# A change to a kernel

A Trainium2 kernel in raw Bass. Each change is traced through the code before it is run; then its result is given, and at the end why.

## The inputs

From the reference program:

~~~python
D_MODEL = 1024
BATCH = 1
SEQ = 128
DEPTH = 1
DEC_BATCH = 1
DEC_SEQ = 512
PAST_LEN = 128
GRID_W = 64
SSD_EXPAND = 2
SSD_D_INNER = SSD_EXPAND * D_MODEL
SSD_HEADDIM = 64
SSD_HEADS = SSD_D_INNER // SSD_HEADDIM
SSD_GROUPS = 8
D_STATE = 128
CONV_W = 5
CHUNK = 128
XBC_DIM = SSD_D_INNER + 2 * SSD_GROUPS * D_STATE
N_HEADS = 16
N_KV_HEADS = 4
HEAD_DIM = D_MODEL // N_HEADS
Q_BLOCK = 128
ROPE_THETA = 10000.0
N_KEYS = 128
N_EXPERTS = N_KEYS * N_KEYS
PEER_HEADS = 8
PEER_TOPK = 16
PEER_DQ = 256
TOK_BLOCK = 128
EPS = 1e-6
IN_SIZES = (SSD_D_INNER, XBC_DIM, SSD_HEADS, SSD_HEADS, N_HEADS * HEAD_DIM,
            N_KV_HEADS * HEAD_DIM, N_KV_HEADS * HEAD_DIM, D_MODEL, D_MODEL)
IN_DIM = SSD_D_INNER + XBC_DIM + 2 * SSD_HEADS + N_HEADS * HEAD_DIM + 2 * N_KV_HEADS * HEAD_DIM + 2 * D_MODEL
kernel_name = "hybrid_ssd_gqa_peer_diffusion_step"
~~~

The reference program's inputs, by name, type and shape:

~~~text
x_prompt: float32 [1, 128, 1024]
x_sample: float32 [1, 512, 1024]
cache_k: float32 [1, 1, 128, 4, 64]
cache_v: float32 [1, 1, 128, 4, 64]
state_ssm_fwd: float32 [1, 1, 32, 64, 128]
state_ssm_bwd: float32 [1, 1, 32, 64, 128]
c: float32 [1, 1024]
c_ctx: float32 [1024]
w_ada: float32 [1, 1024, 6144]
b_ada: float32 [1, 6144]
norm1_w: float32 [1, 1024]
norm2_w: float32 [1, 1024]
w_in: float32 [1, 1024, 9792]
conv_w: float32 [1, 5, 4096]
conv_b: float32 [1, 4096]
a_log_f: float32 [1, 32]
a_log_b: float32 [1, 32]
dt_bias_f: float32 [1, 32]
dt_bias_b: float32 [1, 32]
d_skip: float32 [1, 32]
ssd_norm_w: float32 [1, 2048]
w_ssd_out: float32 [1, 2048, 1024]
q_norm_w: float32 [1, 64]
k_norm_w: float32 [1, 64]
w_attn_out: float32 [1, 1024, 1024]
w_o: float32 [1, 1024, 1024]
w_pq: float32 [1, 1024, 2048]
peer_keys: float32 [1, 8, 2, 128, 128]
peer_u: float32 [1, 16384, 1024]
peer_v: float32 [1, 16384, 1024]
final_norm_w: float32 [1024]
~~~

## The kernel

This version passes the check below. Parts that the changes do not touch are left out, as marked.

~~~python
from contextlib import ExitStack
import concourse.bass as bass
from concourse import mybir
F32 = mybir.dt.float32
F32R = mybir.dt.float32r
U32 = mybir.dt.uint32
BF16 = mybir.dt.bfloat16
ALU = mybir.AluOpType
ACT = mybir.ActivationFunctionType
AX = mybir.AxisListType
P = 128
D = 1024
KD = D // P
T = 640
NT = T // P
TH = T // 2
EPS = 1e-6
UC = 256
HEADS, HP, NS, GROUPS = 32, 64, 128, 8
HPG = HEADS // GROUPS
DI = HEADS * HP
NH, NKV, HD = 16, 4, 64
# ... lines 23 to 27 left out
TD = T - TS
# ... lines 29 to 31 left out
PAD = CW // 2
WC = P + PAD + 4 * P
# ... lines 34 to 36 left out
N_ZG = 16
# ... lines 38 to 50 left out
U_ZG = U_AT + N_AT
U_SO = U_ZG + N_ZG
# ... lines 53 to 60 left out
class Stream:
    def __init__(self, nc, K):
        self.nc, self.K = nc, K
    def load(self, sp, n, slot):
        K = self.K
# ... lines 66 to 69 left out
    def hi(self, act, n, slot, tensor_through=True):
        K = self.K
        act.wait_ge(K.w_loaded[slot], (n - slot + 2) * 8)
        if tensor_through:
            act.wait_ge(K.hilo_free, n + 1)
        self.nc.scalar.activation(K.whi[slot][:, :], K.raw[slot][:, :], ACT.Copy).then_inc(K.w_hi_done, 1)
    def lo(self, dve, n, slot):
        K = self.K
        dve.wait_ge(K.w_hi_done, n + 1)
        self.nc.vector.tensor_tensor(K.wlo[slot][:, :], K.raw[slot][:, :], K.whi[slot][:, :].bitcast(F32),
                                     ALU.subtract).then_inc(K.w_lo_done, 1)
    def ready(self, pe, n):
        pe.wait_ge(self.K.w_lo_done, n + 1)
def mm3(nc, out, lhs, rhs, first, last):
    (lh, ll), (rh, rl) = lhs, rhs
    nc.tensor.matmul(out, lh, rh, start=first, stop=False)
    nc.tensor.matmul(out, lh, rl, start=False, stop=False)
    return nc.tensor.matmul(out, ll, rh, start=False, stop=last)
def phase_modulate(nc, K, ctx):
    S = Stream(nc, K)
    sem = K.phase_semaphores(ctx)
    sb = lambda n, s, d=F32: ctx.enter_context(nc.sbuf_tensor(n, s, d))
# ... lines 92 to 98 left out
    ssq = sb("ssq", [P, NT])
# ... lines 100 to 115 left out
    sq_done = sem("m_sq"); ms_done = sem("m_ms"); rt_done = sem("m_rt"); rstd_done = sem("m_rstd")
    xn_done = sem("m_xn"); xT_done = sem("m_xT"); xT_ev = sem("m_xT_ev"); dt_mm = sem("m_dt_mm"); dt_ev = sem("m_dt_ev"); hf_done = sem("m_hf"); hhi_done = sem("m_hhi"); hlo_done = sem("m_hlo")
    dtw_in = sem("m_dtw_in"); dtw_hi = sem("m_dtw_hi"); dtw_lo = sem("m_dtw_lo")
    row_done = sem("m_row_done"); col_done = sem("m_col"); modc_done = sem("m_modc"); scale_done = sem("m_scale")
# ... lines 120 to 223 left out
    K.x_turned, K.ada_taken, K.steps_split, K.steps_moved, K.lows_done = xT_done, ada_used, dtw_lo, dt_ev, hlo_done
    K.steps_mm, K.masks_made = dt_mm, iota_done
    @block.tensor
    def _(pe):
# ... lines 228 to 260 left out
        wh, wl = (x[0][:, :].rearrange("p (k c) -> p k c", k=KD) for x in (K.whi, K.wlo))
# ... lines 262 to 273 left out
def phase_tokens(nc, K, ctx):
    S = Stream(nc, K)
    sem = K.phase_semaphores(ctx)
    sb = lambda n, s, d=F32: ctx.enter_context(nc.sbuf_tensor(n, s, d))
    PAIRS = N_TOK // 2
    QH, KH = 8, NKV
    PARTS = (3, 4, 2, 5)
    ps, ps_row = K.bank[0:NT], K.bank[NT]
# ... lines 282 to 295 left out
    ss = [sb(f"q_ss{i}", [P, QH]) for i in range(2)]
# ... lines 297 to 308 left out
    bc = lambda ap: ap.partition_broadcast(P).rearrange("p o h -> p (o h)")
# ... lines 310 to 454 left out
    def _(dve):
# ... lines 456 to 462 left out
        def normed(i, t):
# ... lines 464 to 496 left out
            for f, (j, op) in enumerate(((0, ALU.subtract), (1, ALU.add))):
                link(nc.vector.tensor_tensor(t1[:, 0:n], a, tab(0, j), ALU.mult))
                link(nc.vector.tensor_tensor(t2[:, 0:n], b, tab(1, 1 - j), ALU.mult))
                last = nc.vector.tensor_tensor(qo[:, :, :, f, :], t1[:, 0:n], t2[:, 0:n], op)
# ... lines 501 to 562 left out
    def _(pe):
        K.enter(pe)
        def rows(b):
            for j in range(4):
                pe.wait_ge(ada_in[j], 16 * (b + 1))
            for kd in range(KD):
                for j in range(4):
                    nc.tensor.matmul(ps_row[32 * j:32 * j + 2, b % 2 * UC:(b % 2 + 1) * UC], K.silu_c[:, kd, :],
                                     ada[j][:, kd * UC:(kd + 1) * UC], start=(kd == 0), stop=(kd == KD - 1))
            pe.drain().then_inc(ada_used, 1)
# ... lines 573 to 589 left out
        def first_piece():
# ... lines 591 to 593 left out
            wh, wl = (x[0][:, :].rearrange("p (k c) -> p k c", k=KD)[:, :, 0:P] for x in (K.whi, K.wlo))
# ... lines 595 to 598 left out
        def unit(u):
            i, s = u // 2, u % 2
            S.ready(pe, u)
            wh, wl = (x[s][:, :].rearrange("p (k c) -> p k c", k=KD) for x in (K.whi, K.wlo))
# ... lines 603 to 646 left out
def phase_attention(nc, K, ctx):
    S = Stream(nc, K)
    sem = K.phase_semaphores(ctx)
    sb = lambda n, s, d=F32: ctx.enter_context(nc.sbuf_tensor(n, s, d))
    SCALE = float(HD) ** -0.5
    STEPS = [(hp, qt) for hp in range(NH // 2) for qt in range(1, NT)]
# ... lines 653 to 702 left out
    def _(pe):
        def qk(j):
# ... lines 705 to 707 left out
            def score(e, at, n, q_tile, key):
                rows = slice(64 * e, 64 * e + 64)
# ... lines 710 to 730 left out
        def pv(i):
            hp, half = PARTS[i]
            kv = slice((hp // 2) * HD, (hp // 2 + 1) * HD)
            rows = [slice(64 * e, 64 * e + 64) for e in range(2)]
# ... lines 735 to 743 left out
        def piece(p):
# ... lines 745 to 750 left out
            wh, wl = (x[u % 2][:, :].rearrange("p (k c) -> p k c", k=KD) for x in (K.whi, K.wlo))
# ... lines 752 to 838 left out
        K.last_output = lambda dve: output(len(PARTS) - 1)
        K.last_convolution = last_convolution
# ... lines 841 to 891 left out
        K.last_silu = lambda act: silu(GROUPS - 1)
        K.leave(act)
    K.last_store, K.xc_out = (lambda sp: store_xc(sp, GROUPS - 1)), xc_out
    K.all_sums, K.outputs_copied = pv_done, oev
def phase_attn_out(nc, K, ctx):
    S = Stream(nc, K)
    sem = K.phase_semaphores(ctx)
    sb = lambda n, s, d=F32: ctx.enter_context(nc.sbuf_tensor(n, s, d))
    oT = [sb(f"g_oT{i}", [P, KD, T], F32R) for i in range(2)]
    yb = [sb(f"g_yb{i}", [P, 4, TH]) for i in range(2)]
    ps = [[ctx.enter_context(nc.psum_tensor(f"g_ps{s}{i}", [P, TH], F32)) for i in range(4)] for s in range(2)]
    oh_done = sem("g_oh"); ol_done = sem("g_ol"); mm_done = sem("g_mm"); ev_done = sem("g_ev")
    out_done = [sem("g_out0"), sem("g_out1")]
# ... lines 905 to 923 left out
    def _(pe):
        K.enter(pe)
        for i in range(N_AT):
# ... lines 927 to 930 left out
            wh, wl = (x[s][:, :].rearrange("p (k c) -> p k c", k=KD) for x in (K.whi, K.wlo))
# ... lines 932 to 976 left out
    K.yb_evicted, K.yb_out = ev_done, out_done
def phase_ssd(nc, K, ctx):
    S = Stream(nc, K)
    sem = K.phase_semaphores(ctx)
    sb = lambda n, s, d=F32: ctx.enter_context(nc.sbuf_tensor(n, s, d))
    pb = lambda n, s: ctx.enter_context(nc.psum_tensor(n, s, F32))
    XW = HPG * HP
    STEPS = GROUPS * NT
# ... lines 985 to 992 stand in the diff
    pv = [sb(f"s_pv{i}", [P, 4, 2, XW]) for i in range(2)]
    rT = sb("s_rT", [P, 2, 2, HPG, P], F32R)
    dAh = sb("s_dAh", [P, NT, 64], F32R)
    gtr, ltr = sb("s_gtr", [P, P], F32R), sb("s_ltr", [P, P], F32R)
    rTb_done = sem("s_rTb_done"); dA_hi, dA_lo, masks_r = sem("s_dA_hi"), sem("s_dA_lo"), sem("s_masks_r")
    stl = sb("s_stl", [P, P]); stu = sb("s_stu", [P, P])
    A = sb("s_A", [P, HPG, P]); B = sb("s_B", [P, HPG, P])
# ... lines 1000 to 1008 stand in the diff
    tr_mm, xb_done, xs_done, st_mm, st_done = sem("s_tr"), sem("s_xb_done"), sem("s_xs_done"), sem("s_stmm"), sem("s_st_done")
    pv_in = [sem("s_pv_in0"), sem("s_pv_in1")]
    pv_done, pv_step, s_out = sem("s_pv_done"), sem("s_pv_step"), sem("s_s_out")
    rT_done, T_mm, sc_mm, E_done, ml_done = sem("s_rT_done"), sem("s_T"), sem("s_sc"), sem("s_E_done"), sem("s_ml")
    A_done, B_done, PM, M_done = sem("s_A_done"), sem("s_B_done"), sem("s_PM"), sem("s_M_done")
# ... lines 1014 to 1019 stand in the diff
        return ap.unsqueeze(len(ap.shape)).to_broadcast(list(ap.shape) + [n])
    def decay(row, c, g):
        return K.decay[:, row, 4 * g + c * HEADS:4 * g + c * HEADS + HPG]
# ... lines 1023 to 1028 left out
    def pieces_of(q):
        return PIECES[pieces_by(q - 1):pieces_by(q)]
# ... lines 1031 to 1034 left out
    def ssd_steps(q):
        a = q if q < STEPS else None
        b = q - NT if NT <= q < NT + STEPS else None
        f = q - NT - 1 if NT + 1 <= q < NT + 1 + STEPS else None
        return a, b, f
    block = K.block
# ... lines 1041 to 1046 stand in the diff
                sp.wait_ge(tr_mm, NT * (g - 1))
            sp.dma_start(xx[g % 2][:, :, :].rearrange("p m t -> p (m t)"), K.xc_dram[g, :, 0:2 * WC]).then_inc(xx_in[g % 2], 16)
            if g >= 3:
                sp.wait_ge(y_mm, NT * (g - 2))
            sp.dma_start(bc[g % 3][:, :, :].rearrange("p m t -> p (m t)"), K.xc_dram[g, :, 2 * WC:4 * WC]).then_inc(bc_in[g % 3], 16)
        def load_states(g):
            if g >= 2:
                sp.wait_ge(y_mm, NT * (g - 1))
            sp.dma_start(pv[g % 2][:, 0, 0, :], K.state_f[:, 4 * g:4 * g + HPG, :].rearrange("p h d -> p (h d)")).then_inc(pv_in[g % 2], 16)
            sp.dma_start(pv[g % 2][:, 3, 1, :], K.state_b[:, 4 * g:4 * g + HPG, :].rearrange("p h d -> p (h d)")).then_inc(pv_in[g % 2], 16)
        def store_states(g):
            sp.wait_ge(st_done, NT * g + NT)
            sp.dma_start(K.out_new_sf[:, 4 * g:4 * g + HPG, :], heads(st[:, 0, 0, :])).then_inc(s_out, 16)
            sp.dma_start(K.out_new_sb[:, 4 * g:4 * g + HPG, :], heads(st[:, 0, 1, :])).then_inc(s_out, 16)
        def store_y(f):
            g, c = f // NT, f % NT
            sp.wait_ge(gz_done, f + 1)
            if g:
                sp.wait_ge(y_out[c], 16 * g)
            sp.dma_start(K.y_dram[c * P:(c + 1) * P, g * XW:(g + 1) * XW], zst[g % 2][:, c, :]).then_inc(y_out[c], 16)
        def store_piece(u, i):
            if u % 2 and i % 2:
                m = u // 2 * 2 + i // 2
                sp.wait_ge(g_copied, m + 1)
                sp.dma_start(K.gate_dram[m], gst[m % 2][:, :, :].rearrange("p a t -> p (a t)")).then_inc(g_out[m % 2], 16)
        load_group(0)
        load_states(0)
        load_group(1)
# ... lines 1075 to 1081 stand in the diff
                load_states(q // NT)
            if q % NT == 1 and 1 <= q // NT <= GROUPS:
                store_states(q // NT - 1)
            if q >= 1:
                for u, i in pieces_of(q - 1):
                    store_piece(u, i)
                f = ssd_steps(q - 1)[2]
                if f is not None:
                    store_y(f)
# ... lines 1091 to 1101 stand in the diff
        K.enter(pool)
        pool.wait_ge(par_in, 16)
# ... lines 1104 to 1113 left out
        def carry(g, n):
# ... lines 1115 to 1118 left out
            pool.wait_ge(st_done, NT * g + (ORDER.index(c) + 1))
            if n:
                pool.wait_ge(pv_done, 6 * g + n)
# ... lines 1122 to 1125 left out
            nc.gpsimd.tensor_tensor(v[:, to - 1, d, :], v[:, to - 1, d, :], st[:, c, d, :], ALU.add).then_inc(pv_done, 1)
# ... lines 1127 to 1157 left out
    def _(pe):
# ... lines 1159 to 1194 left out
        def outputs(f):
            g, c = f // NT, f % NT
            if f:
                pe.wait_ge(y_done, f)
            if c:
                if 4 * g + c > 1:
                    pe.wait_ge(t3_done, 4 * g + (c - 1))
                pe.wait_ge(pv_done, 6 * g + (c + 2))
                nc.tensor.matmul(ps_so[:, :, :], bc[g % 3][:, 1, c0(c):c0(c) + P], pv[g % 2][:, c - 1], start=True, stop=True)
            pe.wait_ge(M_done, f + 1)
            for h in range(HPG):
                mm = nc.tensor.matmul(ps_y[:, h * HP:(h + 1) * HP], M[f % 2][:, h, :], xb[g % 2][:, c, h * HP:(h + 1) * HP],
                                      start=True, stop=True)
            mm.then_inc(y_mm, 1)
        def piece(u, i):
# ... lines 1210 to 1212 left out
            wh, wl = (x[s][:, :].rearrange("p (k c) -> p k c", k=KD) for x in (K.whi, K.wlo))
            if s == 0:
                n, tc = u // 2 * NT + i, slice(i * P, (i + 1) * P)
# ... lines 1216 to 1222 stand in the diff
                m, half = i // 2, i % 2
                n = u // 2 * 2 + m
                if half == 0 and n:
                    pe.wait_ge(g_copied, n)
                cols = slice(m * P, (m + 1) * P)
                for k in range(4 * half, 4 * half + 4):
                    for lhs, rhs, first, last in ((wh, K.hT[0], k == 0, False), (wh, K.hT[1], False, False),
                                                  (wl, K.hT[0], False, k == KD - 1)):
                        for h in range(2):
                            mm = nc.tensor.matmul(ps_g[:, h, 0:TH], lhs[:, k, cols], rhs[:, k, h * TH:(h + 1) * TH],
# ... lines 1233 to 1239 stand in the diff
                between(b)
            if q == 0:
                pe.wait_ge(K.yb_evicted, 4 * (N_AT - 1))
            for u, i in todo[:split_point(todo)]:
# ... lines 1244 to 1246 left out
            if 1 <= q <= STEPS:
                states(q - 1)
            if f is not None:
                outputs(f)
            if a is not None:
# ... lines 1252 to 1257 stand in the diff
        K.enter(act)
        nc.scalar.activation(dAh[:, :, :], K.dtA[:, :, :], ACT.Copy).then_inc(dA_hi, 1)
        nc.scalar.activation(gtr[:, :], K.tri_gt[:, :], ACT.Copy).then_inc(masks_r, 1)
        nc.scalar.activation(ltr[:, :], K.tri_lt[:, :], ACT.Copy).then_inc(masks_r, 1)
        act.wait_ge(dA_lo, 1)
        def token_major(a):
            g, c = a // NT, ORDER[a % NT]
            act.wait_ge(tr_mm, a + 1)
            if a % NT == 0 and g >= 2:
                act.wait_ge(y_mm, NT * (g - 1))
                act.wait_ge(xd_done, NT * (g - 1))
            nc.scalar.activation(xb[g % 2][:, c, :], ps_tr, ACT.Copy).then_inc(xb_done, 1)
        def chunk_states(a):
            g, k = a // NT, a % NT
            act.wait_ge(st_mm, a + 1)
            if g and k == 0:
                act.wait_ge(pv_done, 6 * g - 5)
            if g and k == 1:
                act.wait_ge(pv_done, 6 * g)
            if g and k == 4:
                act.wait_ge(s_out, 32 * g)
            nc.scalar.activation(st[:, ORDER[k]], ps_st[:, :, :], ACT.Copy).then_inc(st_done, 1)
# ... lines 1280 to 1286 left out
        def exps(b):
            act.wait_ge(T_mm, b + 1)
            if b >= 2:
                act.wait_ge(y_mm, b - 1)
            nc.scalar.activation(M[b % 2][:, :, :], ps_T[:, :, :], ACT.Exp).then_inc(E_done, 1)
        def evacuate(u, i):
            if u % 2 == 0:
                n = u // 2 * NT + i
                act.wait_ge(z_mm, n + 1)
                z = zst[u // 2 % 2]
                if u >= 4:
# ... lines 1298 to 1304 stand in the diff
                    nc.scalar.activation(z[:, :, :], z[:, :, :], ACT.Silu).then_inc(z_silu, 1)
            elif i % 2:
                n = u // 2 * 2 + i // 2
                act.wait_ge(g_mm, n + 1)
                if n >= 2:
                    act.wait_ge(g_out[n % 2], 16 * (n // 2))
                nc.scalar.activation(gst[n % 2][:, :, :], ps_g[:, :, 0:TH], ACT.Copy).then_inc(g_copied, 1)
                if i == 3:
                    act.sem_inc(K.hilo_free, 1)
        def squares(f):
            g, c = f // NT, f % NT
            act.wait_ge(gz_done, f + 1)
# ... lines 1317 to 1325 stand in the diff
                    backward_rT(b + 1)
            for u, i in todo[:split_point(todo)]:
# ... lines 1328 to 1333 left out
                token_major(a)
            for u, i in todo[split_point(todo):]:
# ... lines 1336 to 1341 stand in the diff
        K.enter(dve)
        dve.wait_ge(dA_hi, 1)
# ... lines 1344 to 1353 left out
        def masks(b):
# ... lines 1355 to 1358 left out
            nc.vector.tensor_tensor(stu[:, :], ps_sc, K.tri_ge[:, :], ALU.mult).then_inc(ml_done, 1)
        def mix(b):
            g, c = b // NT, b % NT
            dve.wait_ge(ml_done, b + 1)
            at = 4 * g + HEADS
            nc.vector.tensor_tensor(B[:, :, :], stu[:, :].unsqueeze(1).to_broadcast([P, HPG, P]),
                                    per_head(K.dt[:, c, at:at + HPG], P), ALU.mult).then_inc(B_done, 1)
# ... lines 1366 to 1371 left out
        def finish(f):
            g, c = f // NT, f % NT
            dve.wait_ge(y_mm, f + 1)
            dve.wait_ge(xd_done, f + 1)
            if f:
                dve.wait_ge(gz_done, f)
            y = xd[f % 2]
            if c:
                at = 4 * g + c * HEADS
                nc.vector.tensor_tensor(t3[:, :, :].rearrange("p a (h d) -> p a h d", h=HPG),
                                        ps_so[:, :, :].rearrange("p a (h d) -> p a h d", h=HPG),
                                        per_head(K.decay[:, 0:4:3, at:at + HPG], HP), ALU.mult).then_inc(t3_done, 1)
                nc.vector.tensor_tensor(y[:, :], ps_y[:, 0:XW], xd[f % 2][:, :], ALU.add).then_inc(y_step, 1)
                dve.wait_ge(t3_done, 4 * g + c)
                dve.wait_ge(y_step, 8 * g + (2 * c - 1))
                nc.vector.tensor_tensor(y[:, :], y[:, :], t3[:, 0, :], ALU.add).then_inc(y_step, 1)
                dve.wait_ge(y_step, 8 * g + 2 * c)
                nc.vector.tensor_tensor(y[:, :], y[:, :], t3[:, 1, :], ALU.add).then_inc(y_done, 1)
            else:
                nc.vector.tensor_tensor(y[:, :], ps_y[:, 0:XW], xd[f % 2][:, :], ALU.add).then_inc(y_done, 1)
# ... lines 1392 to 1398 stand in the diff
            if b is not None:
                masks(b)
            if f is not None:
                finish(f)
            if a is not None:
                weighted(a)
            if b is not None:
# ... lines 1406 to 1412 stand in the diff
    sb = lambda n, s, d=F32: ctx.enter_context(nc.sbuf_tensor(n, s, d))
    GW = HPG * HP
    NK = DI // P
    with ExitStack() as gate_ctx:
        ga0 = gate_ctx.enter_context(nc.sbuf_tensor("o_ga0", [P, 2, T], F32))
    K.merged_hi_last = sb("o_mhl", [P, 2, T], F32R)
# ... lines 1419 to 1433 stand in the diff
    mm_done = sem("o_mm"); sig_done = sem("o_sig"); scaled = sem("o_scaled"); other = sem("o_other"); added = sem("o_added")
    def merged_high_of(c):
        return K.merged_hi[:, 2 * c:2 * c + 2, :] if c < 3 else K.merged_hi_last[:, :, :]
# ... lines 1437 to 1442 left out
    block = K.block
    @block.sync
# ... lines 1445 to 1464 stand in the diff
        for c in range(4):
            if c:
                S.load(sp, U_SO + 2 * c + 3, 1)
            S.load(sp, U_SO + 2 * c + 4, 0)
# ... lines 1469 to 1473 left out
    def _(pe):
        K.enter(pe)
        pe.sem_inc(K.so_free, 8)
        def token_factors():
            pe.wait_ge(diag_done, NT)
            for t in range(NT):
# ... lines 1480 to 1486 stand in the diff
            g = k // 2
# ... lines 1488 to 1495 stand in the diff
                    mm = nc.tensor.transpose(tr_bank(k, b)[:, at:at + P], y[g % 3][:, t, (k % 2) * P:(k % 2 + 1) * P], K.ident[:, :])
                mm.then_inc(tr_done, 1)
        def product(kk, s, m, wh, wl):
            k, cols = kk % KD, slice(m * P, (m + 1) * P)
            for lhs, rhs, f, l in ((wh, K.yT[0], kk == 0, False), (wh, K.yT[1], False, False), (wl, K.yT[0], False, kk == NK - 1)):
                for h in range(2):
                    mm = nc.tensor.matmul(ps[s][2 * m + h][:, 0:TH], lhs[:, k, cols], rhs[:, kk, h * TH:(h + 1) * TH], start=f, stop=l)
            return mm
# ... lines 1504 to 1518 stand in the diff
                pe.drain().then_inc(K.hilo_free, 1)
            if kk + 2 < NK:
# ... lines 1521 to 1526 stand in the diff
                    for k in range(KD):
                        mm = product(half * KD + k, c % 2, m, *weights(half))
# ... lines 1529 to 1533 left out
    def _(pool):
        K.enter(pool)
        pool.wait_ge(row_done, 2)
# ... lines 1537 to 1543 left out
    def _(act):
        K.enter(act)
        def high(k):
            for b in range(2):
                act.wait_ge(tr_done, 2 * k + b + 1)
                nc.scalar.activation(K.yT[0][:, k, columns(b)], tr_bank(k, b)[:, 0:width(b)], ACT.Copy, scale=wc[:, k:k + 1]).then_inc(hi_done, 1)
# ... lines 1550 to 1569 stand in the diff
                S.hi(act, 2 * c + (U_SO + 2), 0)
            act.wait_ge(ld[s], 48 * (c // 2) + 48)
            nc.scalar.activation(gb[s][:, :, :], gb[s][:, :, :], ACT.Sigmoid).then_inc(sig_done, 1)
# ... lines 1573 to 1581 left out
    def _(dve):
        K.enter(dve)
        def low(k):
            for b in range(2):
                dve.wait_ge(hi_done, 2 * k + b + 1)
                nc.vector.scalar_tensor_tensor(K.yT[1][:, k, columns(b)], tr_bank(k, b)[:, 0:width(b)], wc[:, k:k + 1],
                                               K.yT[0][:, k, columns(b)].bitcast(F32), ALU.mult, ALU.subtract).then_inc(lo_done, 1)
        def merged_low(c):
# ... lines 1590 to 1603 stand in the diff
            s = c % 2
            if c:
                S.lo(dve, 2 * c + (U_SO + 2), 0)
# ... lines 1607 to 1613 left out
            for b in range(4):
                v = ga[s][:, b // 2, (b % 2) * TH:(b % 2 + 1) * TH]
                nc.vector.tensor_tensor(v, v, ps[s][b][:, 0:TH], ALU.mult).then_inc(K.so_free, 1)
# ... lines 1617 to 1624 left out
    K.all_products, K.merged_split = mm_done, ml
def phase_mix_out(nc, K, ctx):
    S = Stream(nc, K)
    sem = K.phase_semaphores(ctx)
    sb = lambda n, s, d=F32: ctx.enter_context(nc.sbuf_tensor(n, s, d))
    high = lambda k: K.merged_hi[:, k, :] if k < 6 else K.merged_hi_last[:, k - 6, :]
# ... lines 1631 to 1638 left out
    ss = sb("x_ss", [P, NT])
    ps = [ctx.enter_context(nc.psum_tensor(f"x_ps{t}", [P, 2 * UC], F32)) for t in range(NT)]
# ... lines 1641 to 1643 left out
    r_done = sem("x_r"); xn_done = sem("x_xn"); tr_done = sem("x_tr"); hf_done = sem("x_hf_done"); hh = sem("x_hh"); hl = sem("x_hl")
# ... lines 1645 to 1667 left out
    def _(pe):
# ... lines 1669 to 1678 left out
        for n in range(U_O, U_PQ):
            i, s = (n - U_O) // 2, n % 2
            S.ready(pe, n)
            wh, wl = (w[s][:, :].rearrange("p (k c) -> p k c", k=KD) for w in (K.whi, K.wlo))
# ... lines 1683 to 1706 left out
    def _(act):
        K.enter(act)
        def squares(t):
            act.wait_ge(res, NT + t + 1)
            if t >= 2:
                act.wait_ge(tr_done, 2 * (t - 1))
            nc.scalar.activation(xn[t % 2], x[:, t, :], ACT.Square, accum_out=ss[:, t:t + 1]).then_inc(sq_done, 1)
# ... lines 1714 to 1716 left out
        def modulated(t):
            for h in range(2):
                n = half(t, h)
                act.wait_ge(tr_done, n + 1)
                for k in range(4):
                    kd = 4 * h + k
                    nc.scalar.activation(hf(t)[:, kd, :], ps_x[n % 3][:, k, :], ACT.Identity,
                                         scale=K.mul2[:, kd, group(t):group(t) + 1],
# ... lines 1725 to 1782 left out
def phase_route(nc, K, ctx):
    S = Stream(nc, K)
    sem = K.phase_semaphores(ctx)
    sb = lambda n, s, d=F32: ctx.enter_context(nc.sbuf_tensor(n, s, d))
# ... lines 1787 to 1802 left out
    BLOCKS = [(0, 1, 3, 8), (24, 4, 4, 4), (40, 8, 8, 1), (48, 0, 1, 16)]
    ps_S = ctx.enter_context(nc.psum_tensor("r_psS", [P, 2, TS], F32))
    ps_D = [ctx.enter_context(nc.psum_tensor(f"r_psD{m}", [P, TD], F32)) for m in range(2)]
    ps = [ps_S[:, 0, :], ps_D[0][:, :], ps_S[:, 1, :], ps_D[1][:, :]]
# ... lines 1807 to 1819 left out
    tr_done = sem("r_tr"); ev_done = sem("r_ev")
# ... lines 1821 to 1851 left out
    def _(pe):
        K.enter(pe)
        def queries(h, s):
# ... lines 1855 to 1857 left out
            wh, wl = (w[s][:, :].rearrange("p (k c) -> p k c", k=KD) for w in (K.whi, K.wlo))
# ... lines 1859 to 2041 left out
def phase_gates(nc, K, ctx):
    sem = K.phase_semaphores(ctx)
    sb = lambda n, s, d=F32: ctx.enter_context(nc.sbuf_tensor(n, s, d))
    TB, Q, HOT = 64, 8, 3
    STEPS, BLOCKS = TB // Q, TD // TB
# ... lines 2047 to 2053 left out
    ps = [[ctx.enter_context(nc.psum_tensor(f"e_ps{u}{i}", [P, Q // 2, P], F32)) for i in range(2)] for u in range(2)]
# ... lines 2055 to 2058 left out
    K.ae_in = sem("p_ae_in"); K.ve_in = [sem("p_ve_in0"), sem("p_ve_in1")]
    K.gate_products, K.gates_copied, K.rows_copied, K.last_gates = mm_done, ev_done, row_done, stage[(BLOCKS - 1) % 2]
    block = K.block
    @block.sync
    def _(sp):
# ... lines 2064 to 2070 left out
        for b in range(G_PAIRED):
            sp.wait_ge(ev_done, 2 * STEPS * (b + 1))
            rows = K.g_pairs[:, :, b].rearrange("n j i t -> j n (i t)")
# ... lines 2074 to 2099 left out
    def _(pe):
        K.enter(pe)
        def rows(t):
            if t:
                pe.wait_ge(row_done, 2 * t)
            for k in range(KD):
                o = ps_h[k // 4][:, k % 4, :]
                nc.tensor.matmul(o, K.h2S[0][:, k, t * P:(t + 1) * P], identr[:, :], start=True, stop=False)
                mm = nc.tensor.matmul(o, K.h2S[1][:, k, t * P:(t + 1) * P], identr[:, :], start=False, stop=True)
            mm.then_inc(row_mm, 1)
# ... lines 2110 to 2141 left out
def phase_experts(nc, K, ctx):
    sem = K.phase_semaphores(ctx)
    sb = lambda n, s, d=F32: ctx.enter_context(nc.sbuf_tensor(n, s, d))
    TB = 64
# ... lines 2146 to 2151 left out
    OUTS = [(t, d) for t in range(NTD) for d in range(2)]
# ... lines 2153 to 2162 left out
    ss = sb("p_ss", [P, NT])
# ... lines 2164 to 2169 left out
    ps_y = [ctx.enter_context(nc.psum_tensor(f"p_py{i}", [P, 512], F32)) for i in range(len(OUTS))]
# ... lines 2171 to 2177 left out
    y_mm = sem("p_y_mm")
    dot_done = sem("p_dot"); sg_done = sem("p_sg_done"); sw_done = sem("p_sw_done"); v_done = sem("p_v_done"); zeroed = sem("p_zero")
    scaled = sem("p_scaled"); summed = sem("p_summed"); sq_done = sem("p_sq_done"); ms_done = sem("p_ms"); rt_done = sem("p_rt")
    r_done = sem("p_r"); o_done = sem("p_o"); out = sem("p_out")
# ... lines 2182 to 2272 left out
    def _(pe):
        K.enter(pe)
        def hidden(r):
            slot = slot_of(u_unit(r))
            pe.wait_ge(K.w_lo_done, u_unit(r) + 1)
            wh, wl = (x[slot][:, :].rearrange("p (k c) -> p k c", k=KD) for x in (K.whi, K.wlo))
# ... lines 2279 to 2372 left out
    def _(dve):
# ... lines 2374 to 2382 left out
        def gated(n, a):
            dve.wait_ge(g_in[n % 2], 32 * (n // 2 + 1))
            for c in range(2):
                rows = a[:, c, :].rearrange("p (b t) -> p b t", t=TB)
# ... lines 2387 to 2491 left out
def run_phase(nc, K, phase, begins=True, ends=True):
    if begins:
        K.new_ctx, K.new_sems, K.phases_left = ExitStack(), [], K.phases_run
        K.phases_run += 1
    phases_left, sem_ctx, sems = K.phases_left, K.new_ctx, K.new_sems
    def phase_semaphores(ctx):
        def sem(name):
            sems.append(sem_ctx.enter_context(nc.semaphore(name)))
            return sems[-1]
        return sem
    def clear_previous(pool):
        if begins:
            for s in K.previous_sems:
                pool.sem_clear(s)
    def enter(engine):
        if begins and phases_left:
            engine.wait_ge(K.left, 5 * phases_left)
    def leave(engine):
        if ends:
            engine.drain().then_inc(K.left, 1)
    K.phase_semaphores, K.clear_previous, K.enter, K.leave = phase_semaphores, clear_previous, enter, leave
    with ExitStack() as ctx:
        phase(nc, K, ctx)
    if ends:
        K.previous_ctx.close()
        K.previous_ctx, K.previous_sems = K.new_ctx, K.new_sems
def build(nc, K):
    ctx = ExitStack()
    with ctx:
        sb = lambda n, s, d=F32: ctx.enter_context(nc.sbuf_tensor(n, s, d))
        sem = lambda n: ctx.enter_context(nc.semaphore(n))
        K.raw = [sb(f"w_raw{i}", [P, 8 * UC]) for i in range(2)]
        K.whi = [sb(f"w_hi{i}", [P, 8 * UC], F32R) for i in range(2)]
        K.wlo = [sb(f"w_lo{i}", [P, 8 * UC], F32R) for i in range(2)]
        K.w_loaded = [sem("w_loaded0"), sem("w_loaded1")]
        K.previous_ctx, K.previous_sems = ExitStack(), []
        K.left, K.phases_run = sem("phases_left"), 0
        K.block = ctx.enter_context(nc.Block())
        K.w_hi_done, K.w_lo_done, K.hilo_free = (sem(n) for n in ("w_hi_done", "w_lo_done", "hilo_free"))
        K.ident, K.ones, K.iota = sb("ident", [P, P]), sb("ones", [P, P]), sb("iota", [P, P])
        K.tri_le, K.tri_gt, K.tri_ge, K.tri_lt = (sb(n, [P, P]) for n in ("tri_le", "tri_gt", "tri_ge", "tri_lt"))
# ... lines 2533 to 2538 stand in the diff
            K.hT = [h_ctx.enter_context(nc.sbuf_tensor(f"hT{i}", [P, KD, T], F32R)) for i in range(2)]
            with ExitStack() as o:
                K.QT = o.enter_context(nc.sbuf_tensor("QT", [P, KD, T], F32))
                with ExitStack() as kv:
# ... lines 2543 to 2545 left out
                    with ExitStack() as banks:
                        K.bank = [K.pieces[:, 0, :], K.pieces[:, 1, :]]
                        K.bank += [banks.enter_context(nc.psum_tensor(f"t_bank{i}", [P, 2 * UC], F32)) for i in range(2, 8)]
                        run_phase(nc, K, phase_modulate, ends=False)
# ... lines 2550 to 2569 stand in the diff
            K.h2S = [s.enter_context(nc.sbuf_tensor(f"h2S{i}", [P, KD, TS], F32R)) for i in range(2)]
            K.h32 = s.enter_context(nc.sbuf_tensor("h32", [P, KD, TD], F32))
            run_phase(nc, K, phase_mix_out, begins=False)
            K.slotsT = s.enter_context(nc.sbuf_tensor("slotsT", [P, 3, TD], F32))
# ... lines 2574 to 2577 left out
        run_phase(nc, K, phase_experts, begins=False)
# ... lines 2579 to 2582 left out
def kernel(**inputs):
# ... lines 2584 to 2588 left out
    w_in = a["w_in"][0]
    z, xs, bc, cc, dtw, qkv, ga, gb = np.split(w_in, [2048, 4096, 5120, 6144, 6208, 7744, 8768], axis=1)
# ... lines 2591 to 2629 left out
    K = Shared()
# ... lines 2631 to 2638 left out
        setattr(K, name, nc.dram_tensor(name, shape, F32, kind="Internal").ap())
# ... lines 2640 to 2645 left out
~~~

## The check

Each version is built for the chip and then run in the instruction-level simulator with its race detector on. The run must end, and the outputs must be finite and agree with the reference within bounds. A version can fail by a data race, a semaphore race, a deadlock, NaN or inf, wrong values, a read of memory that it has not written, or a refusal by the build. The simulator fills memory that was never written with NaN and refuses most reads of bytes that still belong to an earlier tile.

## Change 1, to the kernel above

~~~diff
--- before.py
+++ after.py
@@ -985,8 +985,7 @@
     ORDER = [4, 3, 2, 1, 0]
     SLOTQ = STEPS + NT + 1
     c0 = lambda c: 0 if c == 0 else P + PAD + (c - 1) * P
-    xx = [sb(f"s_xx{i}", [P, 2, WC]) for i in range(2)]
-    bc = [sb(f"s_bc{i}", [P, 2, WC]) for i in range(3)]
+    zst = [sb(f"s_zst{i}", [P, NT, UC]) for i in range(2)]
     xb = [sb(f"s_xb{i}", [P, NT, XW + NS]) for i in range(2)]
     xs = [sb(f"s_xs{i}", [P, 2, XW]) for i in range(2)]
     st = sb("s_st", [P, NT, 2, XW])
@@ -1000,9 +999,15 @@
     M = [sb(f"s_M{i}", [P, HPG, P]) for i in range(2)]
     t3 = sb("s_t3", [P, 2, XW]); xd = [sb(f"s_xd{i}", [P, XW]) for i in range(2)]
     dsk = sb("s_dsk", [P, HEADS])
-    zst = [sb(f"s_zst{i}", [P, NT, UC]) for i in range(2)]; gst = [sb(f"s_gst{i}", [P, 2, TH]) for i in range(2)]
-    ps_z = pb("s_pz", [P, UC]); ps_trs = pb("s_ptr", [P, XW + 2 * NS]); ps_T = pb("s_pT", [P, HPG, P]); ps_so = pb("s_pso", [P, 2, XW])
-    ps_st = pb("s_pst", [P, 2, XW]); ps_y = pb("s_py", [P, XW])
+    gst = [sb(f"s_gst{i}", [P, 2, TH]) for i in range(2)]
+    bc = [sb(f"s_bc{i}", [P, 2, WC]) for i in range(2)]
+    rows_at = (nc.sbuf_base + 31) // 32 * 32
+    xx = [sb(f"s_xx{i}", [P, 2, WC]) for i in range(2)]
+    bc += [sb("s_bc2", [P, 2, WC])]
+    K.y_rows = [nc.alloc_sbuf_tensor_at(f"o_y{i}", [P, NT, XW], F32, offset=rows_at + i * 4 * NT * XW) for i in range(3)]
+    K.merged_hi = nc.alloc_sbuf_tensor_at("o_mh", [P, 6, T], F32R, offset=rows_at)
+    ps_z = pb("s_pz", [P, 512]); ps_T = pb("s_pT", [P, HPG, P]); ps_so = pb("s_pso", [P, 2, XW]); ps_y = pb("s_py", [P, 512])
+    ps_st = pb("s_pst", [P, 2, XW]); ps_trs = pb("s_ptr", [P, XW + 2 * NS])
     ps_g = pb("s_pg", [P, 2, 512])
     ps_tr, ps_sc = ps_trs[:, 0:XW + NS], ps_trs[:, XW + NS:XW + 2 * NS]
     par_in = sem("s_par"); xx_in = [sem("s_xx_in0"), sem("s_xx_in1")]; bc_in = [sem(f"s_bc_in{i}") for i in range(3)]
@@ -1014,6 +1019,7 @@
     y_mm, xd_done, t3_done, y_step, y_done = sem("s_y"), sem("s_xd_done"), sem("s_t3_done"), sem("s_y_step"), sem("s_y_done")
     y_out = [sem(f"s_y_out{c}") for c in range(NT)]
     z_mm, z_copied, z_silu, gz_done, sq_done = sem("s_zmm"), sem("s_zcp"), sem("s_zsilu"), sem("s_gz"), sem("s_sq_done")
+    K.y_in = [sem(f"o_y_in{i}") for i in range(3)]; K.w_in = sem("o_w_in")
     g_mm, g_copied, g_out = sem("s_gmm"), sem("s_gcp"), [sem("s_gout0"), sem("s_gout1")]
     heads = lambda ap: ap.rearrange("p (h d) -> p h d", d=HP)
     def per_head(ap, n):
@@ -1041,6 +1047,7 @@
     @block.sync
     def _(sp):
         K.enter(sp)
+        sp.dma_start(K.norm_cols[:, :], K.ssd_norm_w).then_inc(K.w_in, 16)
         sp.dma_start(dsk[:, :], K.d_skip.partition_broadcast(P).rearrange("p o h -> p (o h)")).then_inc(par_in, 16)
         def load_group(g):
             if g >= 2:
@@ -1075,7 +1082,16 @@
         for s in range(2):
             sp.wait_ge(K.yb_out[s], 16 * N_AT // 2)
         S.load(sp, U_ZG + 3, 1)
-        for q in range(SLOTQ + 1):
+        def load_rows(g):
+            for c in range(NT):
+                sp.wait_ge(y_out[c], 16 * (g + 1))
+            sp.dma_start(K.y_rows[g % 3][:, :, :], K.y_dram[:, g * XW:(g + 1) * XW].rearrange("(t p) c -> p t c", p=P)).then_inc(K.y_in[g % 3], 16)
+        for q in range(SLOTQ):
+            if q == STEPS + 2:
+                sp.wait_ge(tr_mm, STEPS)
+                sp.wait_ge(y_mm, NT * (GROUPS - 2))
+                for g in range(3):
+                    load_rows(g)
             if q % NT == 0 and 1 <= q // NT and q // NT + 1 < GROUPS:
                 load_group(q // NT + 1)
             if q % NT == 0 and 1 <= q // NT < GROUPS:
@@ -1091,11 +1107,7 @@
                 for u in last_pieces(q - 1):
                     if u + 4 <= N_ZG + 2:
                         S.load(sp, U_ZG + u + 4, u % 2)
-        sp.wait_ge(s_out, GROUPS * 32)
-        for c in range(NT):
-            sp.wait_ge(y_out[c], GROUPS * 16)
-        for s in range(2):
-            sp.wait_ge(g_out[s], GROUPS * 16)
+        K.store_last_y, K.load_y_rows = (lambda sp: store_y(STEPS - 1)), load_rows
         K.leave(sp)
     @block.gpsimd
     def _(pool):
@@ -1216,7 +1228,7 @@
                 if n:
                     pe.wait_ge(z_copied, n)
                 for k in range(KD):
-                    mm = mm3(nc, ps_z[:, :], (K.hT[0][:, k, tc], K.hT[1][:, k, tc]), (wh[:, k, :], wl[:, k, :]),
+                    mm = mm3(nc, ps_z[:, 0:UC], (K.hT[0][:, k, tc], K.hT[1][:, k, tc]), (wh[:, k, :], wl[:, k, :]),
                              k == 0, k == KD - 1)
                 mm.then_inc(z_mm, 1)
             else:
@@ -1233,7 +1245,7 @@
                                                   start=first, stop=last)
                 if half:
                     mm.then_inc(g_mm, 1)
-        for q in range(SLOTQ):
+        for q in range(SLOTQ - 1):
             a, b, f = ssd_steps(q)
             todo = pieces_of(q)
             if b is not None:
@@ -1252,6 +1264,7 @@
                 transposes(a)
             for u, i in todo[split_point(todo):]:
                 piece(u, i)
+        K.last_chunk = lambda pe: outputs(STEPS - 1)
         K.leave(pe)
     @block.scalar
     def _(act):
@@ -1298,7 +1311,7 @@
                     f = n - 2 * NT
                     act.wait_ge(sq_done, f + 1)
                     act.wait_ge(y_out[i], 16 * (f // NT + 1))
-                nc.scalar.activation(z[:, i, :], ps_z[:, :], ACT.Copy).then_inc(z_copied, 1)
+                nc.scalar.activation(z[:, i, :], ps_z[:, 0:UC], ACT.Copy).then_inc(z_copied, 1)
                 if i == NT - 1:
                     act.sem_inc(K.hilo_free, 1)
                     act.wait_ge(z_copied, n + 1)
@@ -1317,9 +1330,9 @@
             nc.scalar.activation(xd[f % 2][:, :], zst[g % 2][:, c, :], ACT.Square, accum_out=K.ssq[:, c, g:g + 1]).then_inc(sq_done, 1)
         backward_rT(0)
         S.hi(act, U_ZG + 1, 1)
-        for q in range(SLOTQ + 1):
+        for q in range(SLOTQ):
             a, b, f = ssd_steps(q)
-            todo = pieces_of(q) if q < SLOTQ else []
+            todo = pieces_of(q)
             if b is not None:
                 exps(b)
                 if b + 1 < STEPS:
@@ -1336,6 +1349,7 @@
                 evacuate(u, i)
             for u in last_pieces(q):
                 S.hi(act, U_ZG + u + 2, u % 2)
+        K.last_squares = lambda act: squares(STEPS - 1)
         K.leave(act)
     @block.vector
     def _(dve):
@@ -1392,7 +1406,7 @@
             dve.wait_ge(y_done, f + 1)
             dve.wait_ge(z_silu, g + 1)
             nc.vector.tensor_tensor(zst[g % 2][:, c, :], y[:, :], zst[g % 2][:, c, :], ALU.mult).then_inc(gz_done, 1)
-        for q in range(SLOTQ + 1):
+        for q in range(SLOTQ - 1):
             a, b, f = ssd_steps(q)
             if q == 1:
                 S.lo(dve, U_ZG + 1, 1)
@@ -1406,7 +1420,10 @@
                 mix(b)
             for u in last_pieces(q - 1):
                 S.lo(dve, U_ZG + u + 2, u % 2)
+        K.last_finish = lambda dve: finish(STEPS - 1)
         K.leave(dve)
+    K.states_out, K.states_carried, K.gates_out, K.squares_done = s_out, pv_done, g_out, sq_done
+    K.states_copied, K.scores_masked, K.y_stepped, K.t3_scaled = st_done, ml_done, y_step, t3_done
 def phase_ssd_out(nc, K, ctx):
     S = Stream(nc, K)
     sem = K.phase_semaphores(ctx)
@@ -1419,15 +1436,13 @@
     ga = [ga0, sb("o_ga1", [P, 2, T])]
     gb = [sb(f"o_gb{i}", [P, 2, T]) for i in range(2)]
     mb = [sb(f"o_mb{i}", [P, 2, T]) for i in range(2)]
-    wc = sb("o_wc", [P, NK]); ss = sb("o_ss", [P, NT]); rrow = sb("o_rrow", [P, T])
-    with ExitStack() as rows_ctx:
-        y = [rows_ctx.enter_context(nc.sbuf_tensor(f"o_y{i}", [P, NT, GW], F32)) for i in range(3)]
-    K.merged_hi = sb("o_mh", [P, 6, T], F32R)
+    wc, y = K.norm_cols, K.y_rows
+    ss = sb("o_ss", [P, NT]); rrow = sb("o_rrow", [P, T])
     ps = [[ctx.enter_context(nc.psum_tensor(f"o_ps{s}{i}", [P, 512], F32)) for i in range(4)] for s in range(2)]
     diag = mb[1][:, 0, :].rearrange("p (t c) -> p t c", t=NT)
     HALF = (slice(0, 3), slice(3, NT))
     ld = [sem("o_ld0"), sem("o_ld1")]
-    y_in = [sem(f"o_y_in{i}") for i in range(3)]; w_in = sem("o_w_in")
+    y_in, w_in = K.y_in, K.w_in
     ss_done = sem("o_ss_done"); ms_done = sem("o_ms"); rt_done = sem("o_rt"); r_done = sem("o_r"); diag_done = sem("o_diag_done")
     row_mm = sem("o_row_mm"); row_done = sem("o_row"); tr_done = sem("o_tr"); hi_done = sem("o_hi"); lo_done = sem("o_lo")
     mh = sem("o_mh_done"); ml = sem("o_ml_done")
@@ -1445,20 +1460,19 @@
     def _(sp):
         K.enter(sp)
         def rows(g):
-            if g >= 3:
-                sp.wait_ge(tr_done, 4 * (g - 2))
-            sp.dma_start(y[g % 3][:, :, :], K.y_dram[:, g * GW:(g + 1) * GW].rearrange("(t p) c -> p t c", p=P)).then_inc(y_in[g % 3], 16)
+            sp.wait_ge(tr_done, 4 * (g - 2))
+            K.load_y_rows(g)
         def block_dmas(c, s):
             sp.dma_start(ga[s][:, :, :], K.gate_dram[2 * c:2 * c + 2].rearrange("m p t -> p m t")).then_inc(ld[s], 16)
             sp.dma_start(gb[s][:, :, :], K.gate_dram[KD + 2 * c:KD + 2 * c + 2].rearrange("m p t -> p m t")).then_inc(ld[s], 16)
             sp.dma_start(mb[s][:, :, :], K.yb_dram[2 * c:2 * c + 2].rearrange("m p t -> p m t")).then_inc(ld[s], 16)
-        rows(0)
-        sp.dma_start(wc[:, :], K.ssd_norm_w).then_inc(w_in, 16)
-        rows(1)
-        rows(2)
+        K.store_last_y(sp)
         S.load(sp, U_SO + 3, 1)
         for g in range(3, GROUPS):
             rows(g)
+        for s in range(2):
+            sp.wait_ge(K.gates_out[s], GROUPS * 16)
+        sp.wait_ge(K.squares_done, GROUPS * NT)
         block_dmas(0, 0)
         sp.wait_ge(row_mm, 1)
         block_dmas(1, 1)
@@ -1480,7 +1494,7 @@
                 for h in range(2):
                     a, b = max(t * P, h * TH), min((t + 1) * P, (h + 1) * TH)
                     if a < b:
-                        mm = nc.tensor.matmul(ps[1][2 + h][:, a - h * TH:b - h * TH], K.ones[:, :], diag[:, t, a - t * P:b - t * P],
+                        mm = nc.tensor.matmul(ps[1][h][:, a - h * TH:b - h * TH], K.ones[:, :], diag[:, t, a - t * P:b - t * P],
                                               start=True, stop=True)
             mm.then_inc(row_mm, 1)
         def transposes(k):
@@ -1488,8 +1502,9 @@
             pe.wait_ge(y_in[g % 3], 16 * (g // 3 + 1))
             if k >= 2:
                 pe.wait_ge(lo_done, 2 * (k - 1))
-            if k == 1:
-                pe.wait_ge(row_done, 2)
+            if k == 0:
+                pe.wait_ge(K.states_copied, GROUPS * NT)
+                pe.wait_ge(K.scores_masked, GROUPS * NT)
             for b in range(2):
                 for t in range(HALF[b].start, HALF[b].stop):
                     at = (t - HALF[b].start) * P
@@ -1504,15 +1519,20 @@
         def weights(half):
             return [x[half][:, :].rearrange("p (k c) -> p k c", k=KD) for x in (K.whi, K.wlo)]
         transposes(0)
-        token_factors()
         transposes(1)
+        K.last_chunk(pe)
         for kk in range(NK):
             half = kk // KD
             if kk % KD == 0:
                 S.ready(pe, U_SO + half)
             pe.wait_ge(lo_done, 2 * kk + 2)
             for m in range(2):
+                if kk == 0 and m == 1:
+                    pe.wait_ge(K.t3_scaled, GROUPS * (NT - 1))
+                    pe.wait_ge(K.y_stepped, 2 * GROUPS * (NT - 1) - 1)
                 mm = product(kk, 0, m, *weights(half))
+            if kk == NK - 2:
+                token_factors()
             if kk == NK - 1:
                 mm.then_inc(mm_done, 1)
             if kk % KD == KD - 1:
@@ -1521,6 +1541,8 @@
                 transposes(kk + 2)
         for c in range(1, 4):
             pe.wait_ge(K.so_free, 4 * c + 4)
+            if c == 1:
+                pe.wait_ge(row_done, 2)
             for half in range(2):
                 S.ready(pe, 2 * c + (U_SO + half))
                 for m in range(2):
@@ -1550,20 +1572,23 @@
         def merged_high(c):
             act.wait_ge(added, c + 1)
             nc.scalar.activation(merged_high_of(c), K.merged[:, 2 * c:2 * c + 2, :], ACT.Copy).then_inc(mh, 1)
-        act.wait_ge(ms_done, 1)
-        nc.scalar.activation(ss[:, :], ss[:, :], ACT.Sqrt).then_inc(rt_done, 1)
-        act.wait_ge(r_done, 1)
-        for t in range(NT):
-            nc.scalar.activation(diag[:, t, :], K.ident[:, :], ACT.Copy, scale=ss[:, t:t + 1]).then_inc(diag_done, 1)
         act.wait_ge(w_in, 16)
-        high(0)
+        for k in range(NK):
+            high(k)
+            if k == 1:
+                K.last_squares(act)
+            if k == 3:
+                act.wait_ge(ms_done, 1)
+                nc.scalar.activation(ss[:, :], ss[:, :], ACT.Sqrt).then_inc(rt_done, 1)
+            if k == 4:
+                act.wait_ge(r_done, 1)
+                for t in range(NT):
+                    nc.scalar.activation(diag[:, t, :], K.ident[:, :], ACT.Copy, scale=ss[:, t:t + 1]).then_inc(diag_done, 1)
+            if k == 12:
+                S.hi(act, U_SO + 2, 0)
         act.wait_ge(row_mm, 1)
         for h in range(2):
-            nc.scalar.activation(rrow[:, h * TH:(h + 1) * TH], ps[1][2 + h][:, 0:TH], ACT.Copy).then_inc(row_done, 1)
-        for k in range(1, NK):
-            high(k)
-            if k == 12:
-                S.hi(act, U_SO + 2, 0)
+            nc.scalar.activation(rrow[:, h * TH:(h + 1) * TH], ps[1][h][:, 0:TH], ACT.Copy).then_inc(row_done, 1)
         for c in range(4):
             s = c % 2
             if c:
@@ -1590,14 +1615,22 @@
             dve.wait_ge(mh, c + 1)
             nc.vector.tensor_tensor(K.merged_lo[:, 2 * c:2 * c + 2, :], K.merged[:, 2 * c:2 * c + 2, :],
                                     merged_high_of(c).bitcast(F32), ALU.subtract).then_inc(ml, 1)
-        nc.vector.tensor_reduce(ss[:, :], K.ssq[:, :, :], axis=AX.X, op=ALU.add).then_inc(ss_done, 1)
-        dve.wait_ge(ss_done, 1)
-        nc.vector.tensor_scalar(ss[:, :], ss[:, :], 1.0 / DI, EPS, ALU.mult, ALU.add).then_inc(ms_done, 1)
-        dve.wait_ge(rt_done, 1)
-        nc.vector.reciprocal(ss[:, :], ss[:, :]).then_inc(r_done, 1)
         dve.wait_ge(w_in, 16)
+        dve.wait_ge(K.states_out, GROUPS * 32)
+        dve.wait_ge(K.states_carried, GROUPS * 6)
         for k in range(NK):
             low(k)
+            if k == 1:
+                K.last_finish(dve)
+                S.lo(dve, U_SO + 1, 1)
+            if k == 2:
+                dve.wait_ge(K.squares_done, GROUPS * NT)
+                nc.vector.tensor_reduce(ss[:, :], K.ssq[:, :, :], axis=AX.X, op=ALU.add).then_inc(ss_done, 1)
+                dve.wait_ge(ss_done, 1)
+                nc.vector.tensor_scalar(ss[:, :], ss[:, :], 1.0 / DI, EPS, ALU.mult, ALU.add).then_inc(ms_done, 1)
+            if k == 3:
+                dve.wait_ge(rt_done, 1)
+                nc.vector.reciprocal(ss[:, :], ss[:, :]).then_inc(r_done, 1)
             if k == 14:
                 S.lo(dve, U_SO + 2, 0)
         for c in range(4):
@@ -2533,6 +2566,7 @@
         K.mul1, K.add1, K.mul2, K.add2 = (sb(n, [P, KD, 2]) for n in ("mul1", "add1", "mul2", "add2"))
         K.silu_c = sb("silu_c", [P, KD, 2])
         K.ssq = sb("ssd_ssq", [P, NT, GROUPS])
+        K.norm_cols = sb("ssd_norm_cols", [P, DI // P])
         K.dt, K.dtA = sb("dt", [P, NT, 64]), sb("dtA", [P, NT, 64])
         K.decay = sb("decay", [P, 6, NT * HEADS])
         with ExitStack() as h_ctx:
@@ -2550,20 +2584,20 @@
                         run_phase(nc, K, phase_tokens, begins=False)
                     run_phase(nc, K, phase_attention, ends=False)
                 run_phase(nc, K, phase_attn_out, begins=False)
-            run_phase(nc, K, phase_ssd)
+            run_phase(nc, K, phase_ssd, ends=False)
         K.so_free = sem("so_free")
         with ExitStack() as m:
             K.merged = m.enter_context(nc.sbuf_tensor("merged", [P, KD, T], F32))
         K.merged_lo = sb("merged_lo", [P, KD, T], F32R)
         with ExitStack() as yc:
             K.yT = [yc.enter_context(nc.sbuf_tensor(f"yT{i}", [P, DI // P, T], F32R)) for i in range(2)]
-            run_phase(nc, K, phase_ssd_out, ends=False)
+            run_phase(nc, K, phase_ssd_out, begins=False, ends=False)
         K.h2D = [sb(f"h2D{i}", [P, KD, TD], F32R) for i in range(2)]
         flat = K.merged[:, :, :].rearrange("p k t -> p (k t)")
         K.hrow, K.ysum = (flat[:, i * NTS * D:(i + 1) * NTS * D].rearrange("p (t d) -> p t d", t=NTS) for i in range(2))
         K.sidx, K.sgate = (flat[:, 4 * D + i * NTS * SLOTS:4 * D + (i + 1) * NTS * SLOTS].bitcast(d).rearrange("p (t s) -> p t s", t=NTS)
                            for i, d in enumerate((U32, F32)))
-        K.g_out = [sem("g_out0"), sem("g_out1")]
+        K.g_out = [sem("gate_rows0"), sem("gate_rows1")]
         K.gathered = [sem(f"gathered{b}") for b in range(RING)]
         with ExitStack() as s:
             v_at = nc.sbuf_base
~~~

### Trace

1. Hunks in order.
- SSD buffers: `zst` moves to the front; `bc[0..1]`, `rows_at`, `xx`, `bc2` come last; `K.y_rows` and `K.merged_hi` are placed at `rows_at`.
- PSUM: `ps_z` and `ps_y` widen to 512, and the bank order changes.
- Semaphores: `K.y_in` and `K.w_in` move into `phase_ssd`.
- SP: early `norm_cols` load, `load_rows` at `q == STEPS + 2`, final store waits removed.
- PE and ACT loops lose a trip and DVE's loses two; `last_chunk`, `last_squares` and `last_finish` are exported.
- `phase_ssd_out`: `y`, `wc` and semaphores come from K; SP order, `token_factors` bank and place, ACT and DVE order all change.
- Build: `K.norm_cols` added; `ends=False` and `begins=False` remove the barrier between the phases; semaphore names change.

2. Trips. STEPS = 40, NT = 5, SLOTQ = 46. The last `f` is 39, at q = 45. PE and DVE now stop at q = 44, so `outputs(39)` and `finish(39)` come from the exports. `mix(39)` and `masks(39)` run at q = 44. SP's `store_y` uses `ssd_steps(q - 1)`, so q = 45 stores 38 and `K.store_last_y` stores 39. `pieces_by` is left out; the explicit `S.lo(dve, U_SO + 1, 1)` fits the last piece falling at q = 44. No lost step is shown.

3. Does `y_rows` collide with live inputs? Per partition, WC = 642, so `xx[i]` and `bc2` are 5136 bytes each: 15408 in all. `y_rows` is 3 x 5120 = 15360, and `merged_hi` is 6 x 640 x 4 = 15360. Even 31 bytes of rounding leaves both inside. `bc2` last serves group 5, finished at y_mm = 30, and SP waits `NT * (GROUPS - 2)` = 30. `xx` is covered by `tr_mm` = 40. Group 7 uses `bc[1]`, below `rows_at`. This closes.

4. Without the barrier, which SSD bytes lie under the next phase's buffers? Let H be the start of `hT`. Each `hT` is 8 x 640 x 4 = 20480 bytes, so SSD starts at S0 = H + 40960. After `h_ctx` closes, `merged` takes H..H+20480; its context closes, and `merged_lo` takes the same place. `yT[0]` is 16 x 640 x 4 = 40960 bytes, at S0 - 20480..S0 + 20480; `yT[1]` is at S0 + 20480..S0 + 61440.
SSD offsets from S0: `zst` 0..10240; `xb[0]` 10240..17920; `xb[1]` 17920..25600 (5 x 384 x 4 = 7680); `xs` to 29696; `st` to 39936; `pv` to 56320; `rT` to 64512; `dAh`, masks, `stl`, `stu` to 67840; `A`, `B` to 71936; `M` to 76032; `t3`, `xd`, `dsk` to 80256; `gst` to 85376; `bc[0..1]` to about 95680, then `rows_at`.
The next phase's other buffers start at 61440 and reach 61440 + 6 x 5120 + 32 + 2560 = 94752, below `rows_at`. So `y_rows` is clear of them.

5. `high(0)` to `high(7)` write over `hT[1]`. They wait `tr_done`, signalled by PE transposes behind all pieces. The Trainium skill's TensorE page has matmuls starting and completing in program order, so the `hT` reads are over. `st` and its DMA stores are covered by `dve.wait_ge(K.states_out, GROUPS * 32)`, and Pool's carry by `K.states_carried` = 48.

6. `low(0)` writes `yT[1][:, 0]`, S0 + 20480..23040, which is `xb[1]` from the end of chunk 1 to part of chunk 3. `outputs(35..38)` read chunks 0 to 3 and precede the transposes on PE. This closes.

7. `low(1)` writes S0 + 23040..25600. Chunk 4 of `xb[1]` starts at 17920 + 4 x 1536 = 24064, and its x columns end at 25088. Does anyone still read it? `outputs(39)` has g = 7, c = 4 and reads `xb[g % 2][:, c, h * HP:(h + 1) * HP]`: exactly bytes 24064..25088.
PE order is `transposes(0)`, `transposes(1)`, `K.last_chunk(pe)`. DVE order is `low(0)`, `low(1)`, then `K.last_finish(dve)`. `low(1)` waits `hi_done` 3 and 4; `high(1)` waits `tr_done` 3 and 4; both come from `transposes(1)`, which is before `last_chunk`.
DVE's other waits are `w_in`, `states_out` = 256 and `states_carried` = 48; none follows `outputs(39)`. The first DVE wait on `y_mm` = 40 is inside `finish(39)`, after `low(1)`. In the other direction, `outputs(39)` waits `y_done` 39, `t3_done`, `pv_done` 48 and `M_done` 40, and none follows `low(1)`. Write and read are unordered both ways. The first half, columns 0:384, ends at 24576 and already hits heads 0 and 1. The suspicion is followed to a race.

8. Is `zst` safe? `high(10)` and `high(11)` write S0 + 5120..10240, which is `zst[1]`. Group 7's five stores read `zst[1]`. `high(10)` needs `y_in[2]` at 32, from `load_rows(5)`, whose `y_out` waits reach 96. Group 7's stores bring `y_out[c]` to 128, which only `load_rows(7)`, used from k = 14, awaits. The Trainium skill's DMA page says completion is not FIFO per issuing engine, so issue order on SP does not close this. A second unordered pair: DMA read against ACT write. `zst[0]` (k = 8, 9) closes, since group 7 stores wait `y_out[c]` = 112 before issue.

9. PSUM. SSD banks are z 0, T 1, so 2, y 3, st 4, trs 5, g 6 and 7; next phase `ps[0]` takes 0..3 and `ps[1]` 4..7. `tr_bank` is left out, but the waits at k == 0 on `states_copied` and `scores_masked` fit banks 4 and 5, and the removed k == 1 wait on `row_done` with `ps[1][2 + h]` fits 6 and 7 for odd k. If so, `transposes(1)` has no printed wait for the last `g_copied` of `ps_g`. This stays open on unseen lines. `last_chunk` writes banks 2 and 3, and `product` at m = 1 waits `t3_scaled` 32 and `y_stepped` 63; together with `lo_done` 2, which follows DVE's `finish(38)`, the earlier chunks are covered. But chunk 39's last read of `ps_y` is its `y_step` 63 add, so the value 63 = 2 x 8 x 4 - 1 agrees with `2 * GROUPS * (NT - 1) - 1`. This closes.

10. Could a hang come first? `last_chunk` needs signals from DVE's own SSD loop: `y_done` 39 from `finish(38)` and `M_done` 40 from `mix(39)`. `low(0)` needs `states_out`, issued by SP inside its loop at q = 41. `token_factors` at kk = 14 needs `diag_done`, fed by ACT after `high(4)` and by DVE after `low(3)`; `squares(39)` needs `gz_done` from `last_finish`, which needs `last_chunk`. No printed cycle. For `norm_cols`, `w_in` = 16 is awaited by ACT and DVE before use.

11. Ranking. The unordered `xb[1]` chunk 4 pair in step 7 is in printed lines and byte arithmetic and is met first; the `zst[1]` pair comes later. If the overwrite wins, values are wrong too, but the race detector should report first. The forecast is a data race between DVE's `low(1)` and PE's `outputs(39)`.

Verdict before the run: it fails with a data race (chance of passing: 10 in 100).

### Result

The version read memory that it had not written, or went out of bounds.

~~~text
RuntimeError: Attempt to read data for sbuf tensor g_yb1 (id: 101) accessed memory that's potentially conflicting with
  - s_ltr (line 981, 
~~~

## Trying a fix

The message, cut in its list, says `g_yb1` was read where `s_ltr` had been written. From the start of the SSD buffers, `QT` and two `oT` fill 61440 bytes, so `yb[0]` is 61440..66560 and `yb[1]` 66560..71680. With `zst` moved forward and `xx`, `bc` moved back, `ltr` is 66304..66816. Only SP waits `K.yb_out`; ACT writes `ltr` right after `K.enter(act)`, while the last store still reads. ACT must wait first; DVE follows through `dA_hi`, and Pool, whose writes are left out, gets its own wait. The lost phase barrier leaves two more gaps: `low(1)` over `xb[1]` (step 7), and likely `transposes(1)` over `ps_g` (step 9). `K.last_finish` before `low(1)` and a wait on `g_copied` supply those orders.

~~~diff
--- before.py
+++ after.py
@@ -1113,4 +1113,6 @@
     def _(pool):
         K.enter(pool)
+        for s in range(2):
+            pool.wait_ge(K.yb_out[s], 16 * N_AT // 2)
         pool.wait_ge(par_in, 16)
         pool.wait_ge(dA_hi, 1)
@@ -1270,4 +1272,6 @@
     def _(act):
         K.enter(act)
+        for s in range(2):
+            act.wait_ge(K.yb_out[s], 16 * N_AT // 2)
         nc.scalar.activation(dAh[:, :, :], K.dtA[:, :, :], ACT.Copy).then_inc(dA_hi, 1)
         nc.scalar.activation(gtr[:, :], K.tri_gt[:, :], ACT.Copy).then_inc(masks_r, 1)
@@ -1425,4 +1429,5 @@
     K.states_out, K.states_carried, K.gates_out, K.squares_done = s_out, pv_done, g_out, sq_done
     K.states_copied, K.scores_masked, K.y_stepped, K.t3_scaled = st_done, ml_done, y_step, t3_done
+    K.gates_evacuated = g_copied
 def phase_ssd_out(nc, K, ctx):
     S = Stream(nc, K)
@@ -1506,4 +1511,6 @@
                 pe.wait_ge(K.states_copied, GROUPS * NT)
                 pe.wait_ge(K.scores_masked, GROUPS * NT)
+            if k == 1:
+                pe.wait_ge(K.gates_evacuated, 2 * GROUPS)
             for b in range(2):
                 for t in range(HALF[b].start, HALF[b].stop):
@@ -1621,5 +1628,5 @@
         for k in range(NK):
             low(k)
-            if k == 1:
+            if k == 0:
                 K.last_finish(dve)
                 S.lo(dve, U_SO + 1, 1)
~~~

Both `K.yb_out` counts end at 32 before ACT or Pool touches the `yb` bytes. `finish(39)` waits `y_mm` 40, so `low(1)` follows `outputs(39)`; `transposes(1)` needs neither, and no printed cycle appears. `g_copied` ends at 16. The `zst[1]` pair of step 8 should close, since later row loads use the same rings as the stores. The main risks are left-out lines: Pool's clearing of older semaphores, and another pair that the first stop hid. Chance of passing: 66 in 100.

The patched version passed the check.

The pass bears out the `yb` overlap; the patched version was not run on a chip. The new waits order ACT's and Pool's start behind the last `yb` stores and cure that fault; ACT's, DVE's and Pool's SSD work no longer starts under those stores. The `low(1)` and `ps_g` hunks were not tested alone, and the second rests on the left-out `tr_bank`. Pool's wait adds no order for its writes: the patch's own context prints `pool.wait_ge(dA_hi, 1)` straight after `par_in`, and `dA_hi` now follows ACT's wait. Nor are Pool's writes all left out, as the try says: `nc.gpsimd.tensor_tensor(v[:, to - 1, d, :]` is printed, behind `st_done`. Waits on `K.yb_out` could stand before `K.leave(sp)` in `phase_attn_out` instead.

## Why change 1 failed

The rule comes from the message: bytes that a store has still to read must not yet belong to a later tile. SP's `drain` into `K.left` does not cover its DMA. Before the change `xx` and all `bc` came first, so the mask lay at 81824..82336, clear of both `yb` buffers. `yb[1]` lay under `pv[1]`, 63648..71840, first loaded after SP's `yb_out` wait.

A chip could store wrong `yb` data: the Trainium skill's DMA page makes the full completion semaphore the author's ordering.

The trace in hindsight. Step 4 went wrong by looking one way only: it placed SSD bytes under the next phase's buffers and did not ask what the moved buffers land on from `phase_attn_out`. The printed `oT`, `yb` and `K.QT`, and SP's wait on `K.yb_out` placed well after `K.enter`, would have shown that a store can outlive the phase boundary.

Step 7's arithmetic holds, and the patched version runs `K.last_finish` after `low(0)`, so that pair is ordered. No run reported it.

Step 8 asked for a wait that the order does not need. `load_rows(5)` is issued after all of group 7's stores on SP's queue, and within one ring a later packet's write follows an earlier packet's read. Store and load each move 128 partitions over all 16 engines, so the full `y_in[2]` count puts the stores' reads first. The patched version adds no wait there and passed.

Step 9 left `ps_g` open; the patched version waits for `g_copied` 16 before `transposes(1)`, which closes it if the banks are as inferred. Step 11 ranked the race first, though the `yb` collision comes at SSD's start.

To carry over. When a change reorders SBUF allocations in a phase, add up the new offsets against the previous phase's buffers too, and find which engine waits for DMAs that outlive the drain before each early write.
